# A change to a kernel

A Trainium2 kernel in Tile. Each change is traced through the code before it is run; then its result is given, and at the end why.

## The inputs

From the reference program:

~~~python
D_MODEL = 1024
BATCH = 1
SEQ = 512
DEPTH = 2
HEAD_DIM = 64
HEADS_A = 8
VDIM_A = 2 * HEAD_DIM
WIDTH_A = HEADS_A * VDIM_A
DILATED_GROUPS = ((128, 1), (512, 4), (2048, 16))
N_GROUPS_B = 3
HEADS_PER_GROUP_B = 4
HEADS_B = N_GROUPS_B * HEADS_PER_GROUP_B
WIDTH_B = HEADS_PER_GROUP_B * HEAD_DIM
D_FF = 4 * D_MODEL
ROPE_THETA = 500000.0
ROT_FRACTION = 4
Q_BLOCK = 128
EPS = 1e-6
NEG_INF = -1e30
Q_A_COLS = HEADS_A * 2 * HEAD_DIM
K_A_COLS = HEADS_A * 2 * HEAD_DIM
V_A_COLS = HEADS_A * VDIM_A
QKV_B_COLS = HEADS_B * HEAD_DIM
GATE_COLS = 2 * D_MODEL
IN_COLS = Q_A_COLS + K_A_COLS + V_A_COLS + 3 * QKV_B_COLS + GATE_COLS
IN_SPLITS = (
    Q_A_COLS,
    Q_A_COLS + K_A_COLS,
    Q_A_COLS + K_A_COLS + V_A_COLS,
    Q_A_COLS + K_A_COLS + V_A_COLS + QKV_B_COLS,
    Q_A_COLS + K_A_COLS + V_A_COLS + 2 * QKV_B_COLS,
    Q_A_COLS + K_A_COLS + V_A_COLS + 3 * QKV_B_COLS,
)
kernel_name = "hybrid_diffattn_dilated_encoder"
def setup_inputs(seed: int = 0) -> dict:
    key = jax.random.key(seed)
    ks = jax.random.split(key, 20)
    D = D_MODEL
    nrm = lambda k, shape, s: jax.random.normal(k, shape, jnp.float32) * s
    x = nrm(ks[0], (BATCH, SEQ, D), 1.0)
    c = nrm(ks[1], (BATCH, D), 1.0)
    offsets = jax.random.randint(ks[2], (BATCH, 1), 0, 1024, dtype=jnp.int32)
    positions = (jnp.arange(SEQ, dtype=jnp.int32)[None, :] + offsets).astype(jnp.int32)
    return {
        "x": x,
        "c": c,
        "positions": positions,
        "ada_w": nrm(ks[3], (DEPTH, D, 6 * D), D ** -0.5),
        "ada_b": nrm(ks[4], (DEPTH, 6 * D), 0.02),
        "norm_mix_g": 1.0 + nrm(ks[5], (DEPTH, D), 0.02),
        "norm_mlp_g": 1.0 + nrm(ks[6], (DEPTH, D), 0.02),
        "w_in": nrm(ks[7], (DEPTH, D, IN_COLS), D ** -0.5),
        "qk_gain_a": 1.0 + nrm(ks[8], (DEPTH, 2, HEAD_DIM), 0.02),
        "lambda_a": nrm(ks[9], (DEPTH, 4, HEAD_DIM), 0.1),
        "subln_g_a": 1.0 + nrm(ks[10], (DEPTH, VDIM_A), 0.02),
        "qk_gain_b": 1.0 + nrm(ks[11], (DEPTH, 2, HEAD_DIM), 0.02),
        "w_branch_a": nrm(ks[12], (DEPTH, WIDTH_A, D), WIDTH_A ** -0.5),
        "w_branch_b": nrm(ks[13], (DEPTH, WIDTH_B, D), WIDTH_B ** -0.5),
        "gate_bias": nrm(ks[14], (DEPTH, GATE_COLS), 0.02),
        "w_out": nrm(ks[15], (DEPTH, D, D), D ** -0.5),
        "w_mlp_up": nrm(ks[16], (DEPTH, D, D_FF), D ** -0.5),
        "w_mlp_down": nrm(ks[17], (DEPTH, D_FF, D), D_FF ** -0.5),
    }
def setup_inputs(seed=0):
    import zlib
    import numpy as np
    out = dict(_drawn_inputs(seed))
    spreads = {}
    factors = {'norm_mix_g': 8.0,
     'norm_mlp_g': 2.74,
     'qk_gain_a': 8.0,
     'lambda_a': 8.0,
     'subln_g_a': 8.0,
     'qk_gain_b': 8.0,
     'gate_bias': 8.0}
    for name, (base, spread) in spreads.items():
        noise = np.random.default_rng([zlib.crc32(name.encode()), seed]).standard_normal(out[name].shape)
        drawn = base * np.exp(spread * noise) if base else spread * noise
        out[name] = __import__('jax').numpy.asarray(drawn.astype(out[name].dtype))
    for name, factor in factors.items():
        out[name] = (out[name] * factor).astype(out[name].dtype)
    return out
~~~

## The kernel

This version passes the check below.

~~~python
import math
from contextlib import ExitStack
import numpy as np
import concourse.bass as bass
import concourse.tile as tile
from concourse import mybir
from concourse._compat import with_exitstack
F32 = mybir.dt.float32
R32 = mybir.dt.float32r
BF = mybir.dt.bfloat16
I32 = mybir.dt.int32
AF = mybir.ActivationFunctionType
OP = mybir.AluOpType
AX = mybir.AxisListType
DEPTH = 2
D = 1024
NT = 4
KT = 8
HEADS = 8
NFF = 32
FCH = 4
EPS = 1e-6
NEG = -1e30
ROT = 16
THETA = 500000.0
NB_Q = 14
def _pi_parts():
    two_pi = 2.0 * math.pi
    c1 = round(two_pi * 2.0 ** 8) / 2.0 ** 8
    c2 = round((two_pi - c1) * 2.0 ** 19) / 2.0 ** 19
    c3 = two_pi - c1 - c2
    return c1, c2, c3
@with_exitstack
def trunk(ctx, tc, x, c, pos, cols, rows, ada_w, w_qkv, w_gate, w_ba, w_bb, w_out, w_up, w_down, out):
    nc = tc.nc
    pool = lambda name, bufs=1, space=bass.MemoryType.SB: ctx.enter_context(
        tc.tile_pool(name=name, bufs=bufs, space=space))
    PS = bass.MemoryType.PSUM
    consts = pool("consts")
    smallp = pool("small", 24)
    msp = pool("ms", 4)
    bigp = pool("big", 24)
    rawp = pool("raw", 4)
    wp = pool("w", 5)
    halfp = pool("half", 10)
    pp = pool("p", 2)
    sp = pool("scr", 2)
    accp = pool("acc", 2, PS)
    ssp = pool("ss", 3, PS)
    tpp = pool("tp", 2, PS)
    pvp = pool("pv", 1, PS)
    dram = pool("dram", 1, bass.MemoryType.DRAM)
    def nosync(after, before):
        tc.add_manual_dep(after.ins, before.ins.name,
                          mybir.DependencyInfo(mybir.DependencyClass.NoSync,
                                               mybir.DependencyReason.DATA), reason="order")
    small = lambda shape, name: smallp.tile(shape, F32, name=name, tag="s")
    ordered = {"on": False}
    floor = [None]
    class Ordered:
        def __init__(self, eng):
            self.eng, self.last = eng, None
        def __getattr__(self, name):
            f = getattr(self.eng, name)
            def call(*a, **k):
                ins = f(*a, **k)
                if ordered["on"] and self.last is not None:
                    nosync(ins, self.last)
                self.last = ins
                return ins
            return call
    T_, V_, S_, G_ = Ordered(nc.tensor), Ordered(nc.vector), Ordered(nc.scalar), Ordered(nc.gpsimd)
    E_ = Ordered(nc.sync)
    matmul = T_.matmul
    transpose = T_.transpose
    big = lambda shape, dt, name: bigp.tile(shape, dt, name=name, tag="big")
    turns = [0]
    def acc(wide=True):
        turns[0] += 1
        if wide and turns[0] % 5 >= 2:
            return ssp.tile([128, 512], F32, name="acc", tag="s")
        return accp.tile([128, 512], F32, name="acc", tag="acc")
    tps = lambda: tpp.tile([128, 4, 128], F32, name="tp", tag="tp")
    cbc = consts.tile([128, D], F32, name="cbc")
    crow = rawp.tile([128, D], F32, name="crow", tag="raw")[0:1]
    E_.dma_start(crow, c)
    post = consts.tile([128, NT], I32, name="post")
    nc.scalar.dma_start(post, pos)
    colt = consts.tile([128, DEPTH, 81], F32, name="colt")
    nc.scalar.dma_start(colt, cols)
    gains = consts.tile([128, DEPTH, 2, 2, 64], F32, name="gains")
    adab = [colt[:, l, 0:48] for l in range(DEPTH)]
    gnorm = {(l, m): colt[:, l, 48 + 8 * m:56 + 8 * m] for l in range(DEPTH) for m in range(2)}
    gb = [colt[:, l, 64:80] for l in range(DEPTH)]
    modT = [consts.tile([128, 48], F32, name=f"modT{l}") for l in range(DEPTH)]
    sg = consts.tile([128, DEPTH], F32, name="sg")
    nlam = consts.tile([128, DEPTH], F32, name="nlam")
    ii = sp.tile([128, 128], F32, name="ii", tag="y")
    G_.iota(ii, pattern=[[-1, 128]], base=0, channel_multiplier=1, allow_small_or_imprecise_dtypes=True)
    identr = consts.tile([128, 128], R32, name="identr")
    V_.tensor_scalar(identr, ii, 0.0, None, op0=OP.is_equal)
    ident = identr.bitcast(F32)
    ones = sp.tile([1, 128], F32, name="ones", tag="y")
    V_.memset(ones, 1.0)
    half_neg = consts.tile([128, 8], F32, name="half_neg")
    V_.memset(half_neg, -0.5)
    sqs = [consts.tile([128, 4, 65], F32, name=f"sq{i}") for i in range(2)]
    for sq in sqs:
        V_.memset(sq[:, :, 64:65], EPS)
    sqn = [0]
    xr = {}
    def load_x(t, src):
        xt = big([128, D], F32, "xt")
        E_.dma_start(xt, src[t])
        return xt
    def ada(l, j, far=False, pool_=False):
        raw = big([128, D], F32, "raw") if far else rawp.tile([128, D], F32, name="raw", tag="raw")
        E_.dma_start(raw, ada_w[l, j])
        m, bias = modT[l][:, j:j + 1], adab[l][:, j:j + 1]
        def add():
            S_.activation(raw, raw, AF.Copy, accum_out=m)
            V_.tensor_add(m, m, bias)
        if pool_:
            G_.tensor_mul(raw, raw, cbc)
            return add
        else:
            ins = V_.tensor_tensor_reduce(raw, raw, cbc, 1.0, bias, OP.mult, OP.add, m)
            if floor[0] is not None:
                nosync(ins, floor[0])
    lam_init = [0.8 - 0.6 * math.exp(-0.3 * l) for l in range(DEPTH)]
    def lambdas():
        lamt = sp.tile([128, DEPTH, 2, 2, 64], F32, name="lamt", tag="f512", bufs=6)
        E_.dma_start(lamt, bass.AP(tensor=rows.tensor, offset=rows.offset + 512, ap=[[0, 128], [1, 512]]))
        for l in range(DEPTH):
            d2 = small([128, 2], "d2")
            lj = sp.tile([128, 2, 64], F32, name="lj", tag="y")
            V_.tensor_mul(lj, lamt[:, l, :, 0], lamt[:, l, :, 1])
            V_.reduce_sum(d2, lj, axis=AX.X)
            e2 = small([128, 2], "e2")
            S_.activation(e2, d2, AF.Exp)
            V_.tensor_sub(nlam[:, l:l + 1], e2[:, 1:2], e2[:, 0:1])
            V_.tensor_scalar(nlam[:, l:l + 1], nlam[:, l:l + 1], -lam_init[l], None, op0=OP.add)
            V_.tensor_scalar(sg[:, l:l + 1], colt[:, l, 80:81], 1.0 - lam_init[l], None, op0=OP.mult)
    magic = 1.5 * 2.0 ** 23
    sn = consts.tile([128, NT, 8], F32, name="sn")
    cs = consts.tile([128, NT, 8], F32, name="cs")
    nsn = consts.tile([128, NT, 8], F32, name="nsn")
    def angles():
        posf = small([128, NT], "posf")
        V_.tensor_copy(posf, post)
        inv_freq = (THETA ** (-np.arange(0, ROT, 2) / ROT)).astype(np.float32)
        kt4 = sp.tile([128, 4, NT, 8], F32, name="kt4", tag="y")
        kk, ka, kb, ang = (kt4[:, i] for i in range(4))
        for i in range(8):
            V_.tensor_scalar(ang[:, :, i], posf, float(inv_freq[i]), None, op0=OP.mult)
        V_.tensor_scalar(kk, ang, 1.0 / (2.0 * math.pi), magic, op0=OP.mult, op1=OP.add)
        V_.tensor_scalar(kk, kk, -magic, None, op0=OP.add)
        V_.tensor_scalar(ka, kk, 1.0 / 2048.0, magic, op0=OP.mult, op1=OP.add)
        V_.tensor_scalar(ka, ka, -magic, 2048.0, op0=OP.add, op1=OP.mult)
        V_.tensor_sub(kb, kk, ka)
        for cp in _pi_parts():
            for kx in (ka, kb):
                V_.scalar_tensor_tensor(ang, kx, -float(cp), ang, op0=OP.mult, op1=OP.add)
        lim = 3.1415925
        V_.tensor_scalar(ang, ang, lim, -lim, op0=OP.min, op1=OP.max)
        V_.scalar_tensor_tensor(kk, ang, -1.0, ang, op0=OP.mult, op1=OP.min)
        V_.tensor_scalar(kk, kk, math.pi / 2.0, None, op0=OP.add)
        def sines():
            S_.activation(sn, ang, AF.Sin)
            S_.activation(cs, kk, AF.Sin)
            V_.tensor_scalar(nsn, sn, -1.0, None, op0=OP.mult)
        return sines
    GT = consts.tile([128, NT, 4, 64], F32, name="GT")
    ST = consts.tile([128, NT, 2, 4, 16], F32, name="ST")
    def tables(l):
        g = gains[:, l]
        G_.tensor_scalar(g[:, :, 0], g[:, :, 0], 0.125, None, op0=OP.mult)
        g4 = g.rearrange("p a b d -> p (a b) d")
        G_.tensor_copy(GT, g4[:, None].to_broadcast([128, NT, 4, 64]))
        for hf in range(2):
            G_.tensor_mul(
                GT[:, :, :, 8 * hf:8 * hf + 8],
                g4[:, None, :, 8 * hf:8 * hf + 8].to_broadcast([128, NT, 4, 8]),
                cs[:, :, None].to_broadcast([128, NT, 4, 8]))
            for ab in range(2):
                for qk in range(2):
                    G_.tensor_mul(
                        ST[:, :, ab, 2 * qk:2 * qk + 2, 8 * hf:8 * hf + 8],
                        g[:, ab, qk, 8 - 8 * hf:16 - 8 * hf][:, None, None].to_broadcast([128, NT, 2, 8]),
                        (nsn, sn)[hf][:, :, None].to_broadcast([128, NT, 2, 8]))
    mask0 = consts.tile([128, 7, 128], BF, name="mask0")
    mask12 = consts.tile([128, 2, 128], BF, name="mask12")
    def masks():
        ii = sp.tile([128, 128], F32, name="ii", tag="y")
        G_.iota(ii, pattern=[[-1, 128]], base=0, channel_multiplier=1, allow_small_or_imprecise_dtypes=True)
        mf = pp.tile([128, 7, 128], F32, name="mf", tag="p")
        G_.iota(mf, pattern=[[-1, 7], [-4, 128]], base=3, channel_multiplier=4,
                allow_small_or_imprecise_dtypes=True)
        V_.scalar_tensor_tensor(mf, mf, -1.0, mf, op0=OP.mult, op1=OP.max)
        V_.tensor_scalar(mask0, mf, 64.0, NEG, op0=OP.is_gt, op1=OP.mult)
        V_.scalar_tensor_tensor(mf[:, 0], ii, -1.0, ii, op0=OP.mult, op1=OP.max)
        V_.tensor_scalar(mask12[:, 0], mf[:, 0], 64.0, NEG, op0=OP.is_gt, op1=OP.mult)
        V_.tensor_scalar(mf[:, 1], ii, 0.25, magic, op0=OP.mult, op1=OP.add)
        V_.tensor_scalar(mf[:, 1], mf[:, 1], -magic, -4.0, op0=OP.add, op1=OP.mult)
        V_.tensor_add(mf[:, 1], mf[:, 1], ii)
        V_.tensor_scalar(mf[:, 1], mf[:, 1], 0.0, -1.0, op0=OP.is_equal, op1=OP.add)
        V_.tensor_scalar(mask12[:, 1], mf[:, 1], -NEG, None, op0=OP.mult)
    def split_w(src, n=1024, scale=None, eng=None, spare=False):
        raw = rawp.tile([128, 1024], F32, name="raw", tag="raw")
        E_.dma_start(raw[:, :n], src)
        if spare:
            hi, lo = (big([128, 1024], R32, n_) for n_ in ("wh", "wl"))
        else:
            hi, lo = (wp.tile([128, 1024], R32, name=n_, tag=n_) for n_ in ("wh", "wl"))
        if scale is None:
            S_.activation(hi[:, :n], raw[:, :n], AF.Copy)
            (eng or V_).tensor_sub(lo[:, :n], raw[:, :n], hi[:, :n].bitcast(F32))
        else:
            S_.activation(hi[:, :n], raw[:, :n], AF.Copy, scale=scale)
            V_.scalar_tensor_tensor(lo[:, :n], raw[:, :n], scale, hi[:, :n].bitcast(F32),
                                           op0=OP.mult, op1=OP.subtract)
        return hi, lo
    def mm3(o, sh, sl, mh, ml, start, stop):
        matmul(o, sh, mh, start=start, stop=False)
        matmul(o, sh, ml, start=False, stop=False)
        matmul(o, sl, mh, start=False, stop=stop)
    def rsq(o, ms):
        G_.tensor_scalar(ms[:, 0:1], ms[:, 0:1], ms[:, 1:2], EPS, op0=OP.add, op1=OP.add)
        G_.tensor_tensor(o, ms[:, 0:1], half_neg[:, :1], op=OP.pow)
    def square(xt, ms, hf):
        junk = sp.tile([128, 512], BF, name="junk", tag="f512", bufs=6)
        S_.activation(junk, xt[:, 512 * hf:512 * hf + 512], AF.Square, scale=1.0 / 32.0, accum_out=ms[:, hf:hf + 1])
    def norm(l, m, t, xt, ms, aT, pairs):
        st = {}
        def scale():
            st["rs"] = small([128, 1], "rs")
            square(xt, ms, 1)
            rsq(st["rs"], ms)
        def scaled():
            st["n"] = big([128, D], F32, "n")
            V_.tensor_scalar(st["n"], xt, st["rs"], None, op0=OP.mult)
        def turn(qs=range(2)):
            n = st["n"]
            bT = modT[l][:, 24 * m:24 * m + 8]
            cols_ = slice(128 * t, 128 * t + 128)
            for q in qs:
                tp = tps()
                for k in range(4):
                    transpose(tp[:, k], n[:, (4 * q + k) * 128:(4 * q + k + 1) * 128], ident)
                h32 = sp.tile([128, 4, 128], F32, name="h32", tag="f512", bufs=6)
                for k in range(4):
                    kt = 4 * q + k
                    S_.activation(h32[:, k], tp[:, k], AF.Identity, scale=aT[:, kt:kt + 1], bias=bT[:, kt:kt + 1])
                for i in range(2):
                    HI.tensor_copy(pairs[2 * q + i][0][:, :, cols_], h32[:, 2 * i:2 * i + 2])
                for i in range(2):
                    hi, lo = pairs[2 * q + i]
                    V_.tensor_sub(lo[:, :, cols_], h32[:, 2 * i:2 * i + 2], hi[:, :, cols_].bitcast(F32))
        return scale, scaled, turn
    def order(on):
        ordered["on"] = on
        if on:
            for e in (T_, V_, S_, G_, E_):
                e.last = None
        else:
            floor[0] = V_.last
    def affine(l, m):
        aT = small([128, KT], "aT")
        sc = modT[l][:, 24 * m + 8:24 * m + 16]
        V_.scalar_tensor_tensor(aT, sc, 1.0, gnorm[l, m], op0=OP.add, op1=OP.mult)
        return aT
    def grow(l, m):
        g = pp.tile([128, D], F32, name="grow", tag="p")
        before = T_.last
        for q in range(2):
            tp = tps()
            for k in range(4):
                j = 24 * m + 16 + 4 * q + k
                ins = transpose(tp[:, k], modT[l][:, j:j + 1].to_broadcast([128, 128]), ident)
                if before is not None:
                    nosync(ins, before)
            S_.activation(g[:, 512 * q:512 * q + 512], tp.rearrange("p a b -> p (a b)"), AF.Copy)
        return g
    def qkv(l, p, ab, hT):
        w, kv, sts = [], [], []
        def outer(kt):
            if kt == 0:
                begin()
                for t in range(NT):
                    pool_, tag = ((ssp, "s"), (ssp, "s"), (ssp, "s"), (pvp, "pv"))[t]
                    sts[t]["ps"] = pool_.tile([128, 512], F32, name="acc", tag=tag)
            wh, wl = w[kt // 2]
            cw = slice(384 * (kt % 2), 384 * (kt % 2) + 384)
            for t in range(NT):
                tk = slice(128 * t, 128 * t + 128)
                mm3(sts[t]["ps"][:, :384], hT[kt][0][:, tk], hT[kt][1][:, tk], wh[:, cw], wl[:, cw],
                    kt == 0, kt == KT - 1)
        def load(i, spare=False):
            w.append(split_w(w_qkv[l, p, i], 768, spare=spare))
        def begin():
            kv.extend([big([128, 2, 512], R32, "q2"), big([128, 2, 512], R32, "k2"),
                       halfp.tile([128, 512], R32, name="kl", tag="half"),
                       halfp.tile([128, NT, 128], F32, name="v", tag="half")])
        def slot(t):
            st = {}
            sts.append(st)
            tk = slice(128 * t, 128 * t + 128)
            def part(k0, k1, f=None):
                if k0 == 0:
                    if t == 0:
                        begin()
                    st["ps"] = acc(False)
                for kt in range(k0, k1):
                    wh, wl = w[kt // 2]
                    cw = slice(384 * (kt % 2), 384 * (kt % 2) + 384)
                    mm3(st["ps"][:, :384], hT[kt][0][:, tk], hT[kt][1][:, tk], wh[:, cw], wl[:, cw],
                        kt == 0, kt == KT - 1)
                if k1 == KT and f is not None:
                    f(st["ps"][:, 384:512])
            def post1():
                ps, v = st["ps"], kv[3]
                ps4 = ps[:, :256].rearrange("p (a d) -> p a d", d=64)
                sq = sqs[sqn[0] % 2]
                sqn[0] += 1
                S_.activation(sq[:, :, :64], ps4, AF.Square, scale=0.125)
                S_.activation(v[:, t], ps[:, 256:384], AF.Copy)
                ms = small([128, 4], "ms4")
                rs = small([128, 4], "rs4")
                V_.reduce_sum(ms, sq, axis=AX.X)
                G_.tensor_tensor(rs, ms, half_neg[:, :4], op=OP.pow)
                y = st["y"] = sp.tile([128, 4, 64], F32, name="y", tag="y")
                g = GT[:, t, 2 * ab:2 * ab + 2][:, :, None].to_broadcast([128, 2, 2, 64])
                V_.tensor_mul(y.rearrange("p (a b) d -> p a b d", b=2),
                              ps4.rearrange("p (a b) d -> p a b d", b=2), g)
                sw = sp.tile([128, 4, 2, 8], F32, name="sw")
                V_.tensor_mul(sw, ps4[:, :, :16].rearrange("p a (h d) -> p a h d", h=2)[:, :, ::-1],
                              ST[:, t, ab].rearrange("p a (h d) -> p a h d", h=2))
                V_.tensor_add(y[:, :, :16], y[:, :, :16], sw.rearrange("p a h d -> p a (h d)"))
                G_.tensor_mul(y, y, rs[:, :, None].to_broadcast([128, 4, 64]))
            def post2():
                y = st["y"]
                T = sp.tile([128, 12, 64], R32, name="T", tag="T", bufs=3)
                S_.activation(T[:, 0:10:3], y, AF.Copy)
                V_.tensor_copy(T[:, 5:9:3], y[:, 2:4])
                V_.tensor_sub(T[:, 1:3], y[:, 0:2], T[:, 0:4:3].bitcast(F32))
                V_.tensor_sub(T[:, 10:12], y[:, 2:4], T[:, 6:10:3].bitcast(F32))
                st["T"] = T.rearrange("p a d -> p (a d)")
            def turn():
                q2, k2, kl, _ = kv
                T = st["T"]
                tp = tps()
                for i, a in enumerate((0, 128, 320, 512)):
                    transpose(tp[:, i].bitcast(R32), T[:, a:a + 128], identr)
                S_.activation(q2[:, :, tk], tp[:, 0:2], AF.Copy)
                S_.activation(k2[:, :, tk], tp[:, 2:4], AF.Copy)
            def turn_kl(o):
                transpose(o.bitcast(R32), st["T"][:, 640:768], identr)
                V_.tensor_copy(kv[2][:, tk], o)
            return {"bank": lambda: st["ps"],
                    "parts": [lambda f: part(0, 3), lambda f: part(3, 6), lambda f: part(6, 8, f)],
                    "turn": turn, "kl": turn_kl, "post1": post1, "post2": post2}
        return {"kv": kv, "load": load, "outer": outer, "slots": [slot(t) for t in range(NT)]}
    last_exp = [None]
    def scores(o, c, qt, kv, ks):
        q2, k2, kl, _ = kv
        matmul(o, q2[:, c, qt], k2[:, c, ks], start=True, stop=False)
        r = slice(64 * c, 64 * c + 64)
        matmul(o, q2[r, c, qt], kl[r, ks], start=False, stop=True)
    def to_T(src, dst):
        tp = tps()
        for t in range(NT):
            transpose(tp[:, t], src[:, t], ident)
        tpf = tp.rearrange("p a b -> p (a b)")
        S_.activation(dst[:, 0], tpf, AF.Copy)
        V_.tensor_sub(dst[:, 1], tpf, dst[:, 0].bitcast(F32))
    def att_a(l, kv, oaT):
        st = {}
        def begin():
            st["pv"] = pvp.tile([128, NT, 128], F32, name="pv", tag="pv")
            st["r"] = small([128, NT, 2], "r0")
        def tile_(t):
            u = {}
            qt = slice(128 * t, 128 * t + 128)
            def score():
                if t == 0:
                    begin()
                nm = small([128, 2], "nm")
                p = u["p"] = pp.tile([128, 2, 512], F32, name="p", tag="p")
                sm = u["sm"] = small([128, 2], "sm")
                ss = [ssp.tile([128, 512], F32, name="s", tag="s") for _ in range(2)]
                for cc in range(2):
                    scores(ss[cc], cc, qt, kv, slice(0, 512))
                    V_.reduce_max(nm[:, cc:cc + 1], ss[cc], axis=AX.X, negate=True)
                    last_exp[0] = S_.activation(p[:, cc], ss[cc], AF.Exp, bias=nm[:, cc:cc + 1],
                                                accum_out=sm[:, cc:cc + 1])
            def mix():
                p, sm, r2 = u["p"], u["sm"], st["r"][:, t]
                V_.reciprocal(r2, sm)
                rho = small([128, 1], "rho")
                V_.scalar_tensor_tensor(rho, sm[:, 0:1], nlam[:, l:l + 1], r2[:, 1:2], op0=OP.mult, op1=OP.mult)
                V_.scalar_tensor_tensor(p[:, 0], p[:, 1], rho, p[:, 0], op0=OP.mult, op1=OP.add)
            def turn():
                tp = tps()
                for k in range(4):
                    transpose(tp[:, k], u["p"][:, 0, 128 * k:128 * k + 128], ident)
                u["wT"] = sp.tile([128, 4, 128], F32, name="wT", tag="f512", bufs=6)
                S_.activation(u["wT"], tp, AF.Copy)
            def value():
                for k in range(4):
                    matmul(st["pv"][:, t], u["wT"][:, k], kv[3][:, k], start=k == 0, stop=k == 3)
            def leave():
                pv = st["pv"]
                if t == 0:
                    st["so"] = small([128, NT], "so")
                    st["o"] = sp.tile([128, NT, 128], F32, name="o", tag="f512", bufs=6)
                o = st["o"]
                S_.activation(o[:, t], pv[:, t], AF.Square, scale=st["r"][:, t, 0:1],
                              accum_out=st["so"][:, t:t + 1])
                S_.activation(o[:, t], pv[:, t], AF.Copy)
                if t == NT - 1:
                    after()
            return {"score": (0, score), "mix": (0, mix), "turn": (2, turn), "value": (2, value),
                    "leave": (3, leave)} | ({"out": (4, lambda: to_T(st["o"], oaT))} if t == NT - 1 else {})
        def after():
            r0, so, o = st["r"][:, :, 0], st["so"], st["o"]
            G_.tensor_scalar(so, so, 1.0 / 128.0, EPS, op0=OP.mult, op1=OP.add)
            f = small([128, NT], "f")
            G_.tensor_tensor(f, so, half_neg[:, :NT], op=OP.pow)
            G_.tensor_mul(f, f, r0)
            G_.tensor_mul(o, o, f[:, :, None].to_broadcast([128, NT, 128]))
        return [tile_(t) for t in range(NT)]
    def att_b(kvs, obT):
        st = {}
        def begin():
            st["pv"] = pvp.tile([128, NT, 2, 64], F32, name="pvb", tag="pv")
            st["sum"] = small([128, NT, 2], "sall")
        def tile_(t, hd):
            u = {}
            qt = slice(128 * t, 128 * t + 128)
            hc = slice(64 * hd, 64 * hd + 64)
            def score():
                if t == 0 and hd == 0:
                    begin()
                s0 = ssp.tile([128, 512], F32, name="s0", tag="s")
                s1 = ssp.tile([128, 512], F32, name="s1", tag="s")
                scores(s0, hd, qt, kvs[0], slice(0, 512))
                for g in (1, 2):
                    scores(s1[:, 128 * g - 128:128 * g], hd, qt, kvs[g], qt)
                e = u["e"] = pp.tile([128, 6, 128], F32, name="e", tag="p")
                n1 = small([128, 1], "n1")
                n2 = small([128, 1], "n2")
                V_.tensor_tensor_reduce(
                    e[:, 0:4].rearrange("p a b -> p (a b)"), s0,
                    mask0[:, 3 - t:7 - t].rearrange("p a b -> p (a b)"),
                    -1.0, 1e38, OP.add, OP.min, n1)
                V_.tensor_tensor_reduce(
                    e[:, 4:6].rearrange("p a b -> p (a b)"), s1[:, 0:256],
                    mask12.rearrange("p a b -> p (a b)"), -1.0, n1, OP.add, OP.min, n2)
                last_exp[0] = S_.activation(e, e, AF.Exp, bias=n2, scale=-1.0,
                                                   accum_out=st["sum"][:, t, hd:hd + 1])
            def turn():
                u["wT"] = []
                for a, n in ((0, 4), (4, 2)):
                    tp = tps()
                    for k in range(n):
                        transpose(tp[:, k], u["e"][:, a + k], ident)
                    wt = sp.tile([128, 4, 128], F32, name="wT", tag="f512", bufs=6)
                    S_.activation(wt[:, :n], tp[:, :n], AF.Copy)
                    u["wT"].append(wt)
            def value():
                pv = st["pv"]
                for k in range(4):
                    matmul(pv[:, t, hd], u["wT"][0][:, k], kvs[0][3][:, k, hc], start=k == 0, stop=False)
                for g in (1, 2):
                    matmul(pv[:, t, hd], u["wT"][1][:, g - 1], kvs[g][3][:, t, hc],
                           start=False, stop=g == 2)
            return {"score": (0, score), "turn": (1, turn), "value": (1, value)} | (
                {"leave": (2, after), "out": (3, lambda: to_T(st["o"], obT))}
                if t == NT - 1 and hd == 1 else {})
        def after():
            rb = small([128, NT, 2], "rb")
            V_.reciprocal(rb, st["sum"])
            o = st["o"] = sp.tile([128, NT, 128], F32, name="ob", tag="f512", bufs=6)
            V_.tensor_mul(o.rearrange("p t (a d) -> p t a d", a=2), st["pv"],
                                 rb[:, :, :, None].to_broadcast([128, NT, 2, 64]))
        return [tile_(t, hd) for t in range(NT) for hd in range(2)]
    def proj_T(w, kts, srcT, o=None):
        ps = acc() if o is None else o
        for i, kt in enumerate(kts):
            wh, wl, c0 = w[i]
            cw = slice(c0, c0 + 128)
            mm3(ps, wh[:, cw], wl[:, cw], srcT[kt][:, 0], srcT[kt][:, 1], i == 0, i == len(kts) - 1)
        return ps
    HI = V_
    NRAW = 3
    SPILL = 2
    POOLED = (2,5)
    spilled = dram.tile([KT, 2, 128, 512], F32, name="spilled")
    EARLY = 3
    LAG = 2
    STRIDE = 2
    TURN = 28
    FIRST = 0
    AHEAD = 4
    def halves(hT):
        pairs = [[big([128, 2, 512], R32, "hT") for _ in range(2)] for _ in range(KT // 2)]
        hT.extend((pairs[kt // 2][0][:, kt % 2], pairs[kt // 2][1][:, kt % 2]) for kt in range(KT))
        return pairs
    def prepare(l):
        hT = []
        return hT, [qkv(l, p, int(p < 6), hT) for p in range(NB_Q)]
    def first_norm():
        nT = [big([128, 2, 512], F32, "nT") for _ in range(4)]
        rs, ns = {}, {}
        def scale(t):
            ms = small([128, 2], "ms")
            rs[t] = small([128, 1], "rs")
            if t < 2:
                for hf in range(2):
                    square(xr[t], ms, hf)
                rsq(rs[t], ms)
            else:
                junk = pp.tile([128, D], F32, name="junk", tag="p")
                V_.tensor_tensor_reduce(junk, xr[t], xr[t], 1.0 / D, EPS, OP.mult, OP.add, ms[:, 0:1])
                G_.tensor_tensor(rs[t], ms[:, 0:1], half_neg[:, :1], op=OP.pow)
        def scaled(t):
            ns[t] = pp.tile([128, D], F32, name="n", tag="p")
            V_.tensor_scalar(ns[t], xr[t], rs[t], None, op0=OP.mult)
        def turn(t):
            for q in range(2):
                tp = tps()
                for k in range(4):
                    transpose(tp[:, k], ns[t][:, (4 * q + k) * 128:(4 * q + k + 1) * 128], ident)
                for i in range(2):
                    S_.activation(nT[2 * q + i][:, :, 128 * t:128 * t + 128], tp[:, 2 * i:2 * i + 2], AF.Copy)
        return nT, scale, scaled, turn
    def first_products(nT, turn, hT, pieces, gslots):
        aT = small([128, KT], "aT")
        gdone = [0] * len(gslots)
        def scales(kt):
            ada(0, 8 + kt, True)
        def rest(kt):
            add = ada(0, kt, True, kt in POOLED)
            if kt % 2 == 0:
                pieces[0]["load"](kt // 2)
            if add is not None:
                add()
        scales(0)
        rest(0)
        turn(3)
        for kt in range(KT):
            V_.scalar_tensor_tensor(aT[:, kt:kt + 1], modT[0][:, 8 + kt:9 + kt], 1.0,
                                    gnorm[0, 0][:, kt:kt + 1], op0=OP.add, op1=OP.mult)
            h32 = sp.tile([128, 512], F32, name="h32", tag="f512", bufs=6)
            S_.activation(h32, nT[kt // 2][:, kt % 2], AF.Identity, scale=aT[:, kt:kt + 1],
                          bias=modT[0][:, kt:kt + 1])
            S_.activation(hT[kt][0], h32, AF.Copy)
            if kt + 1 < KT:
                scales(kt + 1)
            V_.tensor_sub(hT[kt][1], h32, hT[kt][0].bitcast(F32))
            if kt < len(gslots):
                gslots[kt]["load"](True)
            if kt + 1 < KT:
                rest(kt + 1)
            if kt > 5:
                pieces[1]["load"](2 * kt - 12)
                pieces[1]["load"](2 * kt - 11)
            pieces[0]["outer"](kt)
            for i in range(min(kt + 1, len(gslots))):
                gslots[i]["outer"](gdone[i], kt + 1)
                gdone[i] = kt + 1
        lambdas()
        masks()
        for g in gslots:
            g["spill"]()
    order(True)
    for t in range(NT):
        xr[t] = load_x(t, x)
    E_.dma_start(gains, bass.AP(tensor=rows.tensor, offset=rows.offset, ap=[[0, 128], [1, 512]]))
    sines = angles()
    nT, first_scale, first_scaled, first_turn = first_norm()
    def silu(q):
        tp = tps().rearrange("p a b -> p (a b)")
        matmul(tp, ones, crow[:, 512 * q:512 * q + 512], start=True, stop=True)
        S_.activation(cbc[:, 512 * q:512 * q + 512], tp, AF.Silu)
    silu(0)
    first_scale(0)
    silu(1)
    first_scale(1)
    first_scaled(0)
    first_turn(0)
    first_scaled(1)
    first_turn(1)
    first_scale(2)
    first_scale(3)
    sines()
    first_scaled(2)
    first_turn(2)
    first_scaled(3)
    tables(0)
    for l in range(DEPTH):
        if l == 0:
            hT, pieces = prepare(0)
            halves(hT)
        else:
            hT, pieces = nxt
        if l == 0:
            xsrc = x
        else:
            xsrc = x2d
        gates = {}
        def gate_slot(j, i):
            st = {}
            def load(spare=False):
                st["w"] = split_w(w_gate[l, 8 * i + j], spare=spare)
            def outer(k0, k1):
                if k0 == 0:
                    pool_, tag = ((tpp, "tp"), (accp, "acc"))[i]
                    st["ps"] = pool_.tile([128, 512], F32, name="acc", tag=tag)
                wh, wl = st["w"]
                for kt in range(k0, k1):
                    cw = slice(128 * kt, 128 * kt + 128)
                    mm3(st["ps"], wh[:, cw], wl[:, cw], hT[kt][0], hT[kt][1], kt == 0, kt == KT - 1)
            def spill():
                raw = sp.tile([128, 512], F32, name="graw", tag="f512", bufs=6)
                S_.activation(raw, st["ps"], AF.Copy)
                E_.dma_start(spilled[j, i], raw)
            def fetch():
                if i == 0:
                    gates[j] = [halfp.tile([128, 512], F32, name="gate", tag="half") for _ in range(2)]
                E_.dma_start(gates[j][i], spilled[j, i])
                st["src"] = gates[j][i]
                sigmoid()
            def part(k0, k1):
                if k0 == 0:
                    if i == 0:
                        gates[j] = [halfp.tile([128, 512], F32, name="gate", tag="half") for _ in range(2)]
                    if "w" not in st:
                        load()
                    st["ps"] = acc(j >= NRAW)
                wh, wl = st["w"]
                for kt in range(k0, k1):
                    cw = slice(128 * kt, 128 * kt + 128)
                    mm3(st["ps"], wh[:, cw], wl[:, cw], hT[kt][0], hT[kt][1], kt == 0, kt == KT - 1)
                if k1 == KT:
                    src = st["ps"]
                    if j < NRAW:
                        S_.activation(gates[j][i], src, AF.Copy)
                        src = gates[j][i]
                    st["src"] = src
                    if j >= NRAW:
                        sigmoid()
            def sigmoid():
                ins = S_.activation(gates[j][i], st["src"], AF.Sigmoid,
                                           bias=gb[l][:, 8 * i + j:8 * i + j + 1])
                nosync(ins, last_exp[0])
            return {"parts": [lambda f: part(0, 3), lambda f: part(3, 6), lambda f: part(6, 8)],
                    "sigmoid": sigmoid, "load": load, "outer": outer, "spill": spill, "fetch": fetch}
        done = 0
        if l == 0:
            done = NT
            spill_slots = {(j, i): gate_slot(j, i) for j in range(KT - SPILL, KT) for i in range(2)}
            first_products(nT, first_turn, hT, pieces, list(spill_slots.values()))
        oaT = [big([128, 2, 512], R32, "oaT") for _ in range(HEADS)]
        obT = [big([128, 2, 512], R32, "obT") for _ in range(2)]
        slots = []
        for p in range(NB_Q):
            slots += pieces[p]["slots"]
        gslots = [gate_slot(j, i) for j in range(NRAW) for i in range(2)]
        slots += gslots
        due = {}
        tiles = []
        for hf in range(2):
            kvs = [pieces[3 * hf + g]["kv"] for g in range(3)]
            for k, tl in enumerate(att_b(kvs, obT[hf])):
                tiles.append((12 + LAG + 12 * hf + k // 2, k % 2, tl))
        for h in range(HEADS):
            for k, tl in enumerate(att_a(l, pieces[6 + h]["kv"], oaT[h])):
                tiles.append((28 + LAG + 4 * h + k, 0, tl))
        for at, side, tl in tiles:
            for name, (d, stage) in tl.items():
                due.setdefault((at + d, side, name), []).append(stage)
        nq = 4 * NB_Q
        loads = {}
        for p in range(1 + (l == 0), NB_Q):
            for i, (ds, at) in enumerate(((-3, 0), (-1, 1), (-1, 2), (-1, 3))):
                loads.setdefault((4 * p + ds, at), []).append(lambda p=p, i=i: pieces[p]["load"](i))
        for k in range(nq, len(slots)):
            loads.setdefault((k - 1, 1), []).append(slots[k]["load"])
        mods = {k: 16 + i for i, k in enumerate(range(56, 62, 1))}
        MODS = len(mods)
        post1_at, post2_at, turn_at = {}, {}, {}
        for k in range(nq):
            at = k + 1 if k >= done else STRIDE * k + done + FIRST
            post1_at.setdefault((at, k < done), []).append(slots[k])
            post2_at.setdefault((at + (k < done), k < done), []).append(slots[k])
            if k < TURN:
                turn_at.setdefault((at + 2 + (k < done), False), []).append(slots[k])
            else:
                turn_at.setdefault((at + 1, True), []).append(slots[k])
        for k in range(done, max(len(slots), max(x[0] for x in due) + 1)):
            def run(*names):
                for side, n in names:
                    for f in due.get((k, side, n), []):
                        f()
            def load(at):
                for f in loads.get((k, at), []):
                    f()
            if l > 0 and k in early:
                early[k]()
            parts = slots[k]["parts"] if k < len(slots) else [lambda f: None] * 3
            for sl in turn_at.get((k, False), []):
                sl["turn"]()
                sl["kl"]((sl if sl in slots[:done] else slots[k - 1])["bank"]()[:, 384:512])
            for sl in post2_at.get((k, True), []):
                sl["post2"]()
            for sl in post1_at.get((k, False), []):
                sl["post1"]()
            run((0, "leave"), (1, "leave"))
            load(0)
            parts[0](None)
            run((0, "turn"), (0, "score"))
            load(1)
            run((0, "mix"))
            for sl in post2_at.get((k, False), []):
                sl["post2"]()
            parts[1](None)
            run((1, "turn"), (1, "score"))
            due_t = turn_at.get((k, True), [])
            for sl in due_t:
                sl["turn"]()
            load(2)
            parts[2](due_t[0]["kl"] if due_t and k < nq else None)
            if k >= nq:
                for sl in due_t:
                    sl["kl"](tps()[:, 0])
            for sl in post1_at.get((k, True), []):
                sl["post1"]()
            load(3)
            if l == 0 and k in mods:
                ada(0, mods[k])
            run((0, "value"), (1, "value"), (0, "out"), (1, "out"))
        order(False)
        for g in gslots:
            g["sigmoid"]()
        x1 = {}
        zT = []
        wb = None
        for j in range(KT):
            for jj in range(NRAW if j == 0 else j + AHEAD, min(j + 1 + AHEAD, KT)):
                for i in range(2):
                    if l == 0 and (jj, i) in spill_slots:
                        spill_slots[jj, i]["fetch"]()
                        continue
                    for f in gate_slot(jj, i)["parts"]:
                        f(None)
            if l == 0:
                for i in range(MODS + 16 + j, 40, KT):
                    ada(0, i)
            gt = gates[j]
            wh, wl = split_w(w_ba[l, j], scale=sg[:, l:l + 1])
            psa = proj_T([(wh, wl, 128 * k) for k in range(KT)], range(KT), oaT)
            if j % 4 == 0:
                wb = split_w(w_bb[l, j // 4])
            psb = proj_T([(wb[0], wb[1], 256 * (j % 4) + 128 * k) for k in range(2)], range(2), obT)
            za = sp.tile([128, 512], F32, name="za", tag="f512", bufs=6)
            zb = sp.tile([128, 512], F32, name="zb", tag="f512", bufs=6)
            V_.tensor_mul(za, psa, gt[0])
            V_.tensor_mul(zb, psb, gt[1])
            G_.tensor_add(za, za, zb)
            z = big([128, 2, 512], R32, "zT")
            S_.activation(z[:, 0], za, AF.Copy)
            V_.tensor_sub(z[:, 1], za, z[:, 0].bitcast(F32))
            zT.append(z)
        if l + 1 < DEPTH:
            tables(l + 1)
        gm = grow(l, 0)
        hF = []
        pF = halves(hF)
        up = {}
        ms = {}
        for cc in range(2):
            w = [split_w(w_out[l, cc, i], spare=cc == 1 and i == 0) for i in range(4)]
            if cc == 1:
                norms = []
                aT = affine(l, 1)
                order(True)
            cs_ = slice(512 * cc, 512 * cc + 512)
            for t in range(NT):
                if cc == 0:
                    x1[t] = load_x(t, xsrc)
                ps = acc()
                tk = slice(128 * t, 128 * t + 128)
                for kt in range(KT):
                    wh, wl = w[kt // 2]
                    cw = slice(512 * (kt % 2), 512 * (kt % 2) + 512)
                    mm3(ps, zT[kt][:, 0, tk], zT[kt][:, 1, tk], wh[:, cw], wl[:, cw], kt == 0, kt == KT - 1)
                d = sp.tile([128, 512], F32, name="d", tag="f512", bufs=6)
                V_.tensor_mul(d, ps, gm[:, cs_])
                V_.tensor_add(x1[t][:, cs_], x1[t][:, cs_], d)
                if cc == 0:
                    ms[t] = msp.tile([128, 2], F32, name="ms2", tag="ms")
                    square(x1[t], ms[t], 0)
                else:
                    norms.append(norm(l, 1, t, x1[t], ms[t], aT, pF))
                    if t > 0:
                        norms[t - 1][2]([0])
                    norms[t][0]()
                    if t > 0:
                        norms[t - 1][2]([1])
                    norms[t][1]()
                    if t > 0:
                        up[t - 1] = [split_w(w_up[l, t - 1])]
        def up_part(j, lo, hi):
            if j not in up:
                up[j] = [split_w(w_up[l, j])]
            if lo == 0:
                up[j].append(acc())
            (wh, wl), ps = up[j]
            hs = slice(lo, hi)
            for kt in range(KT):
                kc = slice(128 * kt, 128 * kt + 128)
                mm3(ps[:, hs], wh[:, kc], wl[:, kc], hF[kt][0][:, hs], hF[kt][1][:, hs], kt == 0, kt == KT - 1)
            return ps
        for j in range(EARLY):
            up_part(j, 0, 256)
            if j == 1:
                norms[3][2]()
        order(False)
        if l + 1 < DEPTH:
            x2d = dram.tile([NT, 128, D], F32, name=f"x2d{l}")
        for fc in range(NFF // FCH):
            uT = []
            last = fc == NFF // FCH - 1
            for f in range(FCH):
                j = fc * FCH + f
                ps = up_part(j, 256, 512) if j < EARLY else up_part(j, 0, 512)
                r = sp.tile([128, 512], F32, name="r", tag="f512", bufs=6)
                q = sp.tile([128, 512], F32, name="q", tag="f512", bufs=6)
                u = big([128, 2, 512], R32, "uT")
                S_.activation(r, ps, AF.Relu)
                V_.scalar_tensor_tensor(q, ps, 0.0, r, op0=OP.max, op1=OP.mult)
                S_.activation(u[:, 0], q, AF.Copy)
                V_.tensor_sub(u[:, 1], q, u[:, 0].bitcast(F32))
                uT.append(u)
                if l == 0 and fc == 0:
                    for i in range(2):
                        ada(0, 40 + 2 * f + i)
            if fc == 0:
                gf = grow(l, 1)
            if last and l + 1 < DEPTH:
                nxt = prepare(l + 1)
                for i in range(2):
                    nxt[1][0]["load"](i, True)
            for cc in range(2):
                w = [split_w(w_down[l, fc, cc, i]) for i in range(2)]
                cs_ = slice(512 * cc, 512 * cc + 512)
                if last and l + 1 < DEPTH and cc == 0:
                    nxt[1][0]["load"](2)
                ahead = last and cc == 1 and l + 1 < DEPTH
                if ahead:
                    pairs = halves(nxt[0])
                    aT = affine(l + 1, 0)
                    norms = []
                    order(True)
                for t in range(NT):
                    ps = acc()
                    tk = slice(128 * t, 128 * t + 128)
                    for f in range(FCH):
                        wh, wl = w[f // 2]
                        cw = slice(512 * (f % 2), 512 * (f % 2) + 512)
                        mm3(ps, uT[f][:, 0, tk], uT[f][:, 1, tk], wh[:, cw], wl[:, cw], f == 0, f == FCH - 1)
                    d = sp.tile([128, 512], F32, name="d", tag="f512", bufs=6)
                    V_.tensor_mul(d, ps, gf[:, cs_])
                    (V_ if last else G_).tensor_add(x1[t][:, cs_], x1[t][:, cs_], d)
                    if last and l == DEPTH - 1:
                        E_.dma_start(out[t, :, cs_], x1[t][:, cs_])
                    if last and l + 1 < DEPTH and cc == 0:
                        ms[t] = msp.tile([128, 2], F32, name="ms2", tag="ms")
                        square(x1[t], ms[t], 0)
                    if ahead:
                        norms.append(norm(l + 1, 0, t, x1[t], ms[t], aT, pairs))
                        if t > 1:
                            norms[t - 2][2]([0])
                        norms[t][0]()
                        E_.dma_start(x2d[t], x1[t])
                        if t > 0:
                            norms[t - 1][1]()
                        if t > 1:
                            norms[t - 2][2]([1])
                if ahead:
                    nxt[1][0]["load"](3)
                    norms[3][1]()
                    early = {i: norms[2 + i][2] for i in range(2)}
            if l + 1 < DEPTH and not last:
                for i in range(8 if fc < 6 else 0):
                    ada(l + 1, fc * 8 + i)
_ORDER = ["x", "c", "pos", "cols", "rows", "ada_w", "w_qkv", "w_gate", "w_ba", "w_bb", "w_out", "w_up",
          "w_down"]
def _layout(i):
    C = np.ascontiguousarray
    a = {}
    a["x"] = C(np.asarray(i["x"])[0].reshape(128, NT, D).transpose(1, 0, 2))
    a["c"] = C(i["c"])
    a["pos"] = C(np.asarray(i["positions"])[0].reshape(128, NT))
    a["ada_w"] = C(np.asarray(i["ada_w"]).transpose(0, 2, 1)).reshape(DEPTH, 48, 128, D)
    per_col = lambda n, k: np.asarray(i[n]).reshape(DEPTH, k, 128).transpose(2, 0, 1)
    a["cols"] = C(np.concatenate([per_col("ada_b", 48), per_col("norm_mix_g", 8), per_col("norm_mlp_g", 8),
                                  per_col("gate_bias", 16), per_col("subln_g_a", 1)], axis=2))
    a["rows"] = C(np.concatenate([
        np.stack([np.asarray(i["qk_gain_a"]), np.asarray(i["qk_gain_b"])], axis=1).ravel(),
        np.asarray(i["lambda_a"]).ravel()]))
    w = np.asarray(i["w_in"]).reshape(DEPTH, 4, 2, 128, -1)
    starts = [[o + 256 * g + 128 * hf for o in (3072, 3840, 4608)] for hf in range(2) for g in range(3)]
    starts += [[o + 128 * h for o in (0, 1024, 2048)] for h in range(HEADS)]
    pieces = []
    for st in starts:
        pc = np.concatenate([w[..., s:s + 128] for s in st], axis=-1)
        pieces.append(pc.transpose(0, 1, 3, 2, 4).reshape(DEPTH, 4, 128, 768))
    a["w_qkv"] = C(np.stack(pieces, axis=1))
    def stationary(m):
        dd, k, n = m.shape
        return C(m.reshape(dd, k // 128, 128, n // 128, 128).transpose(0, 3, 2, 1, 4)).reshape(
            dd, n // 128, 128, k)
    def moving(m):
        dd, k, n = m.shape
        return C(m.reshape(dd, k // 256, 2, 128, n // 512, 512).transpose(0, 4, 1, 3, 2, 5)).reshape(
            dd, n // 512, k // 256, 128, 1024)
    a["w_gate"] = stationary(np.asarray(i["w_in"])[:, :, 5376:])
    a["w_ba"] = stationary(np.asarray(i["w_branch_a"]))
    a["w_bb"] = C(stationary(np.asarray(i["w_branch_b"])).reshape(DEPTH, 2, 4, 128, 256)
                  .transpose(0, 1, 3, 2, 4)).reshape(DEPTH, 2, 128, 1024)
    a["w_out"] = moving(np.asarray(i["w_out"]))
    a["w_up"] = stationary(np.asarray(i["w_mlp_up"]))
    wd = moving(np.asarray(i["w_mlp_down"]))
    nf = NFF // FCH
    a["w_down"] = C(wd.reshape(DEPTH, 2, nf, FCH // 2, 128, 1024).transpose(0, 2, 1, 3, 4, 5))
    return a
def kernel(**inputs):
    import concourse.bacc as bacc
    from concourse.bass_utils import run_bass_kernel_spmd
    a = _layout(inputs)
    nc = bacc.Bacc("TRN2", target_bir_lowering=False, num_devices=1, dynamic_dma_scratch_size=1024)
    arrays, args = {}, []
    for name in _ORDER:
        arrays[f"in_{name}"] = a[name]
        args.append(nc.dram_tensor(f"in_{name}", a[name].shape, mybir.dt.from_np(a[name].dtype),
                                   kind="ExternalInput").ap())
    args.append(nc.dram_tensor("out_x", (NT, 128, D), F32, kind="ExternalOutput").ap())
    with tile.TileContext(nc, schedule_with_timeline_sim=True) as tc:
        trunk(tc, *args)
    r = run_bass_kernel_spmd(nc, [arrays], core_ids=[0])
    y = np.asarray(r.results[0]["out_x"])
    return np.ascontiguousarray(y.transpose(1, 0, 2)).reshape(1, 512, D)
~~~

## The check

Each version is built for the chip and then run in the instruction-level simulator with its race detector on. The run must end, and the outputs must be finite and agree with the reference within bounds. A version can fail by a data race, a semaphore race, a deadlock, NaN or inf, wrong values, a read of memory that it has not written, or a refusal by the build. The simulator fills memory that was never written with NaN and refuses most reads of bytes that still belong to an earlier tile. Tile gives a tile its slot at its first write; tiles of one tag take their slots in the order in which the code first writes them, while other ready work may be reordered; a deadlock over slots is found when the kernel is built.

## Change 1, to the kernel above

~~~diff
--- before.py
+++ after.py
@@ -309,7 +309,7 @@
                 if k0 == 0:
                     if t == 0:
                         begin()
-                    st["ps"] = acc(False)
+                    st["ps"] = acc(4 * p + t in WIDE)
                 for kt in range(k0, k1):
                     wh, wl = w[kt // 2]
                     cw = slice(384 * (kt % 2), 384 * (kt % 2) + 384)
@@ -499,6 +499,7 @@
     EARLY = 3
     LAG = 2
     STRIDE = 2
+    WIDE = (*range(12),)
     TURN = 28
     FIRST = 0
     AHEAD = 4
@@ -863,6 +864,7 @@
                     aT = affine(l + 1, 0)
                     norms = []
                     order(True)
+                    nxt[1][0]["load"](3)
                 for t in range(NT):
                     ps = acc()
                     tk = slice(128 * t, 128 * t + 128)
@@ -889,9 +891,8 @@
                         if t > 1:
                             norms[t - 2][2]([1])
                 if ahead:
-                    nxt[1][0]["load"](3)
                     norms[3][1]()
-                    early = {i: norms[2 + i][2] for i in range(2)}
+                    early = {1 + i: norms[2 + i][2] for i in range(2)}
             if l + 1 < DEPTH and not last:
                 for i in range(8 if fc < 6 else 0):
                     ada(l + 1, fc * 8 + i)
~~~

### Trace

1. The hunks, in the diff's order.
 - `st["ps"] = acc(4 * p + t in WIDE)`: the projection bank of slot 4p+t may now come from `ssp` (tag "s", 3 bufs) as well as `accp` (tag "acc", 2 bufs).
 - `WIDE = (*range(12),)`: slots 0 to 11, that is pieces 0, 1 and 2.
 - `nxt[1][0]["load"](3)` moves ahead of the last `for t` loop of cc == 1. It touches tags raw, wh and wl.
 - `early` keys change from 0, 1 to 1, 2, moving the turns of tokens 256:384 and 384:512 in layer 1.

2. Is the name `WIDE` bound when read? `part` is a closure inside `trunk`. `WIDE` is assigned before the main loop calls any `parts`, and `p`, `t` are arguments of `qkv` and `slot`. The name resolves. Both pools give [128, 512] F32 tiles, so shapes and engine rules are unchanged.

3. Which pool does `acc` choose in layer 0? `if wide and turns[0] % 5 >= 2` decides. Before the main loop nothing calls `acc`: `silu` and `first_norm` use `tps()`, `outer` of the pieces takes its tiles from `((ssp, "s"), (ssp, "s"), (ssp, "s"), (pvp, "pv"))[t]`, and gate `outer` takes them from tpp and accp. So turns is 0. With `done = NT` the loop begins at k = 4:
 - k=4: turns 1, 1 % 5 = 1, accp.
 - k=5: turns 2, 2 % 5 = 2, ssp.
 - k=6: 3, ssp. k=7: 4, ssp. k=8: 5 % 5 = 0, accp.
 In the old code all of these were accp.

4. Are the three "s" slots free at k=5? They hold the banks of slots 0, 1 and 2, written by `outer`. For k < done, `at = STRIDE * k + done + FIRST`, giving 4, 6, 8. `post1_at` is (4, True), (6, True), (8, True), `post2` comes one iteration later, and the turn is at at + 3: 7, 9, 11.
 At the turn the line is `sl["kl"]((sl if sl in slots[:done] else slots[k - 1])["bank"]()[:, 384:512])`. For slots 0 to 2 that is the slot's own bank, so slot 0's "s" tile is written by a transpose and read by `V_.tensor_copy(kv[2][:, tk], o)` at k=7. Slot 1's tile lives until k=9 and slot 2's until k=11. None is finished at k=5.

5. Could the k=7 transpose run ahead of slot 5's matmuls? `order(True)` precedes the input loads and `order(False)` comes only after the k loop, so `nosync(ins, self.last)` chains every T_ instruction in written order. The kl transpose of slot 0 is therefore held behind the matmuls of slot 5, written at k=5.
 Slot 5's first matmul is the fourth first write of tag "s", with three bufs. It needs slot 0, 1 or 2's tile released, and a release needs all accessors of that tile. The earliest of those is slot 0's transpose and copy at k=7. Slot 5's matmul waits for the release; the release waits for the transpose; the transpose waits for slot 5's matmul. The cycle closes.

6. Does some other "s" slot open? `ssp = pool("ss", 3, PS)` has three. No tile of tag "s" precedes `outer`'s, since `acc` had not been called, and the attention tiles that also use the tag begin at 12 + LAG = 14, later. PSUM is full too: 2 + 3 + 2 + 1 banks make 8.

7. Layer 1 has no such pinned tiles: `done = 0`, each projection bank ends with `post1` at the top of the next iteration, before the next `acc`. No cycle appears there.

8. `early` at 1 and 2: `early[k]()` runs before the slot's parts. Slot 2 (k=2) reads tokens 256:384, filled at k=1; slot 3 reads 384:512, filled at k=2. The moves keep the writes ahead of the reads.

9. `load(3)` moved: in tag wh the order is cc=0's two, load(2), cc=1's two, then load(3). The sixth of these takes the buffer of cc=0's first weight, whose matmuls were written earlier and outside the new order section. No circular wait is seen.

10. Weighing: the layer 1 edits close. The layer 0 use of "s" at slot 5 does not: it needs a bank that is only given up by PE work chained after it, on every schedule. This should be found as a deadlock over slots at build, before any simulated value.

Verdict before the run: it deadlocks (chance of passing: 4 in 100).

### Result

The version deadlocked.

~~~text
DeadlockException: Deadlock detected!
Tile acc_773 (needed by I-774, InstMatmult from kernel.py::66) is waiting for a slot of tag 's' of pool 'ss' (bufs=3); all of that tag's slots are held by acc_319, acc_320, acc_321.
Tile raw_1186 (needed by I-1187, InstDMACopy from kernel.py::66) is waiting for a slot of tag 'raw' (without tag= or offset=, a tile's tag is its name) of pool 'raw' (bufs=4); all of that tag's slots are held by raw_1042, raw_902, raw_922, raw_934.
If the tiles on a line above must be live at the same time, raise bufs= for their tag or give some of them another tag.
  line 951, in kernel: with tile.TileContext(nc, schedule_with_timeline_sim=True) as tc:
~~~

## Trying a fix

Steps 4 and 5 found it: acc_773 is slot 5's bank, and acc_319 to acc_321 are the `outer` banks. The raw_1186 line is likely its consequence. Layer 0 needs `accp` until slot 0's bank is free at k=7; later slots and layer 1 may stay wide.

~~~diff
--- before.py
+++ after.py
@@ -310,5 +310,5 @@
                     if t == 0:
                         begin()
-                    st["ps"] = acc(4 * p + t in WIDE)
+                    st["ps"] = acc(4 * p + t in WIDE and (l > 0 or 4 * p + t > 6))
                 for kt in range(k0, k1):
                     wh, wl = w[kt // 2]
~~~

Layer 0 slots 4 to 6 return to `accp`. Slot 7, at turn 4, takes the bank freed by slot 0's kl copy, written before it. Turns 5 and 6 choose `accp`; slots 10 and 11 find slot 7's and slot 1's banks released, while slot 2's goes at k=11. PSUM stays at eight banks. The remaining risk is a second fault in layer 1, from `early` or `load(3)`, which the build never vouched for, but both keep writes ahead of reads. Chance of passing: 90 in 100.

The patched version passed the check.

The run confirms that keeping layer 0's slots 4 to 6 on `accp` ends the cycle; the patched version was not run on a chip. It cures the fault and adds no `nosync` edge. It gives up the `ssp` banks of slots 5 and 6 in layer 0. "Layer 0 slots 4 to 6 return to `accp`" is inexact: slot 4, at turn 1, never left it. The moved `load(3)` and the `early` keys passed only together with the rest.

## Why change 1 failed

Tile gives a slot at the first write and frees it after its tile's last use. When every buf of a tag is held, a new request waits for one holder's release, so at least one release must not depend on work chained behind that request, here on the tensor engine under `order(True)`. Before the change `acc(False)` protected these lines: it took `accp` whatever `turns` was, so no bank of a main-loop projection slot asked for an "s" slot while `outer`'s banks were pinned.

On a chip. The build stops while the instructions are being ordered, so no program exists and nothing reaches a chip.

The trace in hindsight. Steps 4 and 5 decided it, with the turn count of step 3 and the three bufs of `ssp` in step 6, and they hold. The patched version keeps the moved `load(3)` and the `early` keys 1 and 2, so what steps 8 and 9 say of them is borne out in the build and the simulator. It also lets the first twelve slots of layer 1 take `ssp`, which agrees with step 7.

To carry over. When a tile request is moved to another pool tag, list the tiles of that tag still live at that iteration and the instructions that must finish before each is released. If the bufs are all taken and every one of these releases depends, directly or through another engine, on work ordered behind the new request's first write, the build deadlocks. The last use need not be on the tensor engine: here it is the vector copy `V_.tensor_copy(kv[2][:, tk], o)`, which waits for the chained transpose.
